# A change to a kernel

A Trainium2 kernel in Tile. Each change is traced through the code before it is run; then its result is given, and at the end why.

## The inputs

From the reference program:

~~~python
D_MODEL = 1024
BATCH = 1
SEQ = 256
DEPTH = 1
MEM_LEN = 256
MEM_HEADS = 4
MEM_HEAD_DIM = D_MODEL // MEM_HEADS
A_HEADS = 8
A_HEAD_DIM = 64
A_WIDTH = A_HEADS * A_HEAD_DIM
MOBA_BLOCK = 256
MOBA_TOPK = 3
B_HEADS = 4
B_QK_DIM = 64
B_V_DIM = 2 * B_QK_DIM
B_QK_WIDTH = B_HEADS * 2 * B_QK_DIM
B_WIDTH = B_HEADS * B_V_DIM
MIX_WIDTH = A_WIDTH + B_WIDTH
IN_WIDTH = 3 * A_WIDTH + 2 * B_QK_WIDTH + B_WIDTH
IN_SPLITS = [A_WIDTH, 2 * A_WIDTH, 3 * A_WIDTH, 3 * A_WIDTH + B_QK_WIDTH, 3 * A_WIDTH + 2 * B_QK_WIDTH]
N_ATT_HEADS = A_HEADS + B_HEADS
REL_BUCKETS = 32
REL_MAX_DIST = 128
D_FF = -(-8 * D_MODEL // (3 * 256)) * 256
Q_BLOCK = 128
EPS = 1e-6
NEG_INF = -1e30
kernel_name = "hybrid_moba_diffattn_parallel_heads"
_drawn_inputs = setup_inputs
def setup_inputs(seed: int = 0) -> dict:
    key = jax.random.key(seed)
    ks = jax.random.split(key, 24)
    f32 = jnp.float32
    def w(k, shape, fan_in):
        return jax.random.normal(k, shape, f32) * (fan_in ** -0.5)
    def gain(k, shape):
        return 1.0 + 0.02 * jax.random.normal(k, shape, f32)
    return {
        "x": jax.random.normal(ks[0], (BATCH, SEQ, D_MODEL), f32),
        "mem": jax.random.normal(ks[1], (BATCH, MEM_LEN, D_MODEL), f32),
        "mix_norm_g": gain(ks[2], (DEPTH, D_MODEL)),
        "w_in": w(ks[3], (DEPTH, D_MODEL, IN_WIDTH), D_MODEL),
        "moba_out_g": gain(ks[4], (DEPTH, A_WIDTH)),
        "diff_lambda": 0.1 * jax.random.normal(ks[5], (DEPTH, 4, B_QK_DIM), f32),
        "diff_subln_g": gain(ks[6], (DEPTH, B_V_DIM)),
        "w_out": w(ks[7], (DEPTH, MIX_WIDTH, D_MODEL), MIX_WIDTH),
        "rel_bias_table": 0.5 * jax.random.normal(ks[8], (REL_BUCKETS, N_ATT_HEADS), f32),
        "cross_norm_g": gain(ks[9], (DEPTH, D_MODEL)),
        "mem_norm_g": gain(ks[10], (DEPTH, D_MODEL)),
        "w_cq": w(ks[11], (DEPTH, D_MODEL, MEM_HEADS * MEM_HEAD_DIM), D_MODEL),
        "w_ck": w(ks[12], (DEPTH, D_MODEL, MEM_HEADS * MEM_HEAD_DIM), D_MODEL),
        "w_cv": w(ks[13], (DEPTH, D_MODEL, MEM_HEADS * MEM_HEAD_DIM), D_MODEL),
        "w_co": w(ks[14], (DEPTH, MEM_HEADS * MEM_HEAD_DIM, D_MODEL), MEM_HEADS * MEM_HEAD_DIM),
        "ffn_norm_g": gain(ks[15], (DEPTH, D_MODEL)),
        "w_gate": w(ks[16], (DEPTH, D_MODEL, D_FF), D_MODEL),
        "w_up": w(ks[17], (DEPTH, D_MODEL, D_FF), D_MODEL),
        "w_down": w(ks[18], (DEPTH, D_FF, D_MODEL), D_FF),
        "final_norm_g": gain(ks[19], (D_MODEL,)),
    }
def setup_inputs(seed=0):
    import zlib
    import numpy as np
    out = dict(_drawn_inputs(seed))
    spreads = {}
    factors = {'moba_out_g': 5.146,
     'diff_subln_g': 5.799,
     'cross_norm_g': 8.0,
     'mem_norm_g': 8.0,
     'ffn_norm_g': 4.955,
     'final_norm_g': 2.853}
    for name, (base, spread) in spreads.items():
        noise = np.random.default_rng([zlib.crc32(name.encode()), seed]).standard_normal(out[name].shape)
        drawn = base * np.exp(spread * noise) if base else spread * noise
        out[name] = __import__('jax').numpy.asarray(drawn.astype(out[name].dtype))
    for name, factor in factors.items():
        out[name] = (out[name] * factor).astype(out[name].dtype)
    return out
~~~

## The kernel

This version passes the check below. Parts that the changes do not touch are left out, as marked.

~~~python
import math
from contextlib import ExitStack
import numpy as np
import concourse.bass as bass
import concourse.tile as tile
from concourse import mybir
from concourse.masks import make_identity
from concourse._compat import with_exitstack
FT = mybir.dt.float32
FR = mybir.dt.float32r
AF = mybir.ActivationFunctionType
OP = mybir.AluOpType
AX = mybir.AxisListType
P = 128
D = 1024
S = 256
KT = D // P
FF = 2816
NFF = FF // P
EPS = 1e-6
NWARM = 6
RATE = 0.625
NEG = -1e30
LAMBDA_INIT = 0.8 - 0.6 * math.exp(0.0)
def rel_buckets():
    n = np.arange(S)
    big = np.maximum(n, 16).astype(np.float32) / np.float32(16)
    large = 16 + (np.log(big) / np.float32(math.log(128 / 16)) * np.float32(16)).astype(np.int32)
    return np.where(n < 16, n, np.minimum(large, 31))
@with_exitstack
def layer(ctx: ExitStack, tc: tile.TileContext, x, mem, mix_norm_g, w_in, moba_out_g, diff_lambda,
          diff_subln_g, w_out, rel_bias_table, cross_norm_g, mem_norm_g, w_cq, w_ck, w_cv, w_co,
          ffn_norm_g, w_gate, w_up, w_down, final_norm_g, out):
    nc = tc.nc
    ctx.enter_context(tc.manual_schedule())
    const = ctx.enter_context(tc.tile_pool(name="const", bufs=1))
    slots = ctx.enter_context(tc.tile_pool(name="slots", bufs=1))
    wpool = ctx.enter_context(tc.tile_pool(name="wpool", bufs=3))
    small = ctx.enter_context(tc.tile_pool(name="small", bufs=3))
    dram = ctx.enter_context(tc.tile_pool(name="dram", bufs=1, space=bass.MemoryType.DRAM))
    ps = ctx.enter_context(tc.tile_pool(name="ps", bufs=1, space=bass.MemoryType.PSUM))
    def slot(i, dt=FR):
        return slots.tile([P, KT, S], dt, name=f"b{i}", tag=f"b{i}")
    def acc(name="acc"):
        return ps.tile([P, 2, 256], FT, name=name, tag="acc", bufs=3)
    def att(name="att"):
        return ps.tile([P, 2, 256], FT, name=name, tag="att", bufs=3)
    def obank(name="ob"):
        return ps.tile([P, 512], FT, name=name, tag="ob", bufs=2)
    chunks = []
    def cols(w, c):
        return w[0, :, c * 256:(c + 1) * 256].rearrange("(k p) c -> p k c", p=P), (KT, 256)
    def rows(w, r, c, nk, nc_):
        return (w[0, r * P:(r + nk) * P, c * nc_:(c + 1) * nc_].rearrange("(k p) c -> p k c", p=P),
                (nk, nc_))
    for base in (0, 6):
        qk = [cols(w_in, base + i) for i in range(4)]
        chunks += [qk[0], qk[2], qk[1], qk[3]]
        v0 = 2 if base == 0 else 5
        chunks += [rows(w_in, 0, v0, 4, 512), rows(w_in, 4, v0, 4, 512)]
    chunks += [cols(w_ck, i) for i in range(4)]
# ... lines 62 to 69 left out
    NP = 4
    raws, ready = {}, {}
    state = {"dma": 0, "part": 0, "use": 0, "done": 0, "slot": 0, "credit": 0.0, "pool": ()}
    def wdma(parts=1):
        i = state["dma"]
        if i >= len(chunks):
            return
        state["dma"] = i + 1
        src, (a, b) = chunks[i]
        t = wpool.tile([P, a, b], FT, name="wr", tag="wr")
        n = a // parts
        for q in range(parts):
            nc.sync.dma_start(t[:, q * n:(q + 1) * n, :], src[:, q * n:(q + 1) * n, :])
        raws[i] = t
    held = []
    def wflush():
        while held:
            eng, l, t, h = held.pop()
            eng.tensor_tensor(l, t, h, op=OP.subtract)
    def wpart():
# ... lines 90 to 95 left out
        if q == 0:
            ready[i] = (wpool.tile([P, a, b], FR, name="wh", tag="wh"),
                        wpool.tile([P, a, b], FR, name="wl", tag="wl"))
# ... lines 99 to 102 left out
        held.append((nc.gpsimd if q in state["pool"] else nc.vector, l, t, h))
# ... lines 104 to 106 left out
    todo = {}
    def at(slot, fn, *args):
        todo.setdefault(max(slot, state["slot"] + 1), []).append((fn, args))
    def later(n, fn, *args):
        at(state["slot"] + n, fn, *args)
    def tick():
        state["slot"] += 1
        for fn, args in todo.pop(state["slot"], ()):
            fn(*args)
        use = state["use"]
        lead = state["part"] - NP * use
        state["credit"] += 0.5 if lead >= 6 or state["slot"] < 24 else 0.5625
        while state["credit"] >= 1.0:
            state["credit"] -= 1.0
            if state["part"] < NP * (state["done"] + 3):
                wpart()
    def wuse():
        i = state["use"]
        state["use"] = i + 1
        if i:
            while state["part"] < NP * (i + 1):
                wpart()
            if state["part"] == NP * (i + 1):
                wflush()
        return ready[i]
    def run(steps, done=True):
        for n, (fn, args) in enumerate(steps):
            fn(*args)
            if done and n == len(steps) - 1:
                state["done"] += 1
            tick()
    tT = const.tile([12, 32], FT, name="tT")
    nc.gpsimd.dma_start(tT, rel_bias_table.rearrange("b h -> h b"))
    gvA = const.tile([8, P], FT, name="gvA")
# ... lines 141 to 147 left out
    w0 = wpool.tile([P, wa_, wb_], FT, name="wr", tag="wr")
# ... lines 149 to 155 left out
    wdma()
    memn = slot(3, FT)
    warm = const.tile([P, 1], FT, name="warm")
    nc.vector.memset(warm, 0.0)
    nc.scalar.activation(warm, warm, AF.Exp)
    still = const.tile([P, 512], mybir.dt.bfloat16, name="still")
    nc.vector.memset(still, 0.0)
    clock = obank("clock")
    for _ in range(NWARM):
        nc.tensor.matmul(clock, still[:, 0:P], still, start=True, stop=True)
    ident = const.tile([P, P], FT, name="ident")
    make_identity(nc, ident)
    ones = const.tile([P, P], FT, name="ones")
    nc.gpsimd.memset(ones, 1.0)
    mhalf = const.tile([P, 8], FT, name="mhalf")
    nc.gpsimd.memset(mhalf, -0.5)
    gvB = const.tile([29, P], FT, name="gvB")
# ... lines 173 to 177 left out
    lp = const.tile([P, 4, 64], FT, name="lp")
    nc.sync.dma_start(lp.rearrange("p a b -> p (a b)"),
                        bass.AP(tensor=diff_lambda.tensor, offset=diff_lambda.offset,
                                ap=[[0, P], [1, 256]]))
    mixer = ExitStack()
    mx = mixer.enter_context(tc.tile_pool(name="mixer", bufs=1))
    strip = mx.tile([12, 384], FT, name="strip")
    bias = mx.tile([P, 12, 256], FT, name="bias")
# ... lines 186 to 193 left out
    strip_d = dram.tile([nr, 12, 384], FT, name="strip_d")
    nc.sync.dma_start(strip_d.rearrange("r h c -> h r c"), strip[:, None, :].to_broadcast([12, nr, 384]))
    sd = strip_d[:, :, :]
    def bias_load(h0, n):
        for q in range(P // nr):
            nc.sync.dma_start(bias[q * nr:(q + 1) * nr, h0:h0 + n, :], bass.AP(
                tensor=sd.tensor, offset=sd.offset + 127 - q * nr + 384 * h0,
                ap=[[12 * 384 - 1, nr], [384, n], [1, 256]]))
    sq = const.tile([P, D], FT, name="sq")
    gT = const.tile([P, 37], FT, name="gT")
    G_MIX, G_CROSS, G_MEM, G_FFN, G_MOBA, G_SUB = 0, 8, 16, 24, 32, 36
    def g(i):
        return gT[:, i:i + 1]
    def load_g(gv, r, n):
        gp = obank("gp")
        nc.tensor.transpose(gp[:, 0:n], gv, ident[:n, :n])
        nc.vector.tensor_copy(gT[:, r:r + n], gp[:, 0:n])
    def load_g_rest():
        load_g(gvB, 8, 29)
        nc.vector.tensor_scalar(gT[:, 36:37], gT[:, 36:37], 1.0 - LAMBDA_INIT, None, op0=OP.mult)
    def rstd(ssum, n, width, name):
        t = small.tile([P, n], FT, name=name + "v", tag=f"rv{n}")
        nc.vector.tensor_scalar(t, ssum, 1.0 / width, EPS, op0=OP.mult, op1=OP.add)
        r = const.tile([P, n], FT, name=name)
        nc.gpsimd.tensor_tensor(r, t, mhalf[:, :n], op=OP.pow)
        return r
    def row_bcast(r2, name):
        pr = obank("pr").rearrange("p (a b) -> p a b", a=2)
        for t in range(2):
            nc.tensor.transpose(pr[:, 0, t * P:(t + 1) * P], r2[:, t:t + 1].to_broadcast([P, P]), ident)
        R = const.tile([P, 1, 256], FT, name=name)
        nc.scalar.activation(R[:, 0, :], pr[:, 0, :], AF.Copy)
        return R
    def transposed(src, j, bank):
        for a in range(2):
            for t in range(2):
                nc.tensor.transpose(bank[:, a, t * P:(t + 1) * P],
                                    src[:, t, (2 * j + a) * P:(2 * j + a + 1) * P], ident)
    def split_g(dH, dL, j, srcs, gi):
        for k, a in ((2 * j, 0), (2 * j + 1, 1)):
            nc.scalar.activation(dH[:, k, :], srcs[:, a, :], AF.Copy, scale=g(gi + k))
        for k, a in ((2 * j, 0), (2 * j + 1, 1)):
            nc.vector.scalar_tensor_tensor(dL[:, k, :], srcs[:, a, :], g(gi + k), dH[:, k, :],
                                           op0=OP.mult, op1=OP.subtract)
    def split(dH, dL, src):
        nc.scalar.activation(dH, src, AF.Copy)
        nc.vector.tensor_tensor(dL, src, dH, op=OP.subtract)
    def ws(o, w, a, k, first, last):
        (h, l), (aH, aL) = w, a
        for c in range(2):
            cs = slice(c * P, (c + 1) * P)
            for q, (m, b) in enumerate(((h, aH), (h, aL), (l, aH))):
                nc.tensor.matmul(o[:, c, :], m[:, k, cs], b[:, k, :], start=first and c == 0 and q == 0,
                                 stop=last and q == 2, skip_group_check=True)
    def ws_steps(o, w, a, kts=range(KT)):
        return [(ws, (o, w, a, k, k == 0, k == KT - 1)) for k in kts]
    def as_(o, a, ka, ts, w, kw, cs, start, stop):
        (aH, aL), (h, l) = a, w
        for q, (m, b) in enumerate(((aH, h), (aL, h), (aH, l))):
            nc.tensor.matmul(o, m[:, ka, ts], b[:, kw, cs], start=start and q == 0,
                             stop=stop and q == 2, skip_group_check=True)
    def flat(t):
        return t.rearrange("p a b -> p (a b)")
    xT = const.tile([P, KT, S], FT, name="xT")
    hH, hL = slot(1), slot(2)
    h = (hH, hL)
    def x_t(j):
        b = att("xb") if j < 3 else obank("xb").rearrange("p (a b) -> p a b", a=2)
        transposed(xv, j, b)
        xs = xT[:, 2 * j:2 * j + 2, :]
        if j == 0:
            split_g(hH, hL, j, b, G_MIX)
            at(3, nc.vector.tensor_copy, xs, b)
            return
        if j % 2:
            nc.scalar.activation(xs, b, AF.Copy)
        else:
            nc.vector.tensor_copy(xs, b)
        split_g(hH, hL, j, xs, G_MIX)
    RX = {}
    def x_stats():
        ss = const.tile([P, 2], FT, name="ssx")
        for t in range(2):
            nc.scalar.activation(sq, xv[:, t, :], AF.Square, accum_out=ss[:, t:t + 1])
        RX[1] = rstd(ss, 2, D, "rx")
    def x_row():
        RX[0] = row_bcast(RX[1], "RX")
    lam = const.tile([P, 1], FT, name="lam")
    nlam = const.tile([P, 1], FT, name="nlam")
    def load_lambda():
        ls = const.tile([P, 4], FT, name="ls")
        for i in range(2):
            nc.vector.scalar_tensor_tensor(sq[:, :64], lp[:, 2 * i, :], 1.0, lp[:, 2 * i + 1, :], op0=OP.mult,
                                           op1=OP.mult, accum_out=ls[:, i:i + 1])
        nc.scalar.activation(ls[:, 2:4], ls[:, 0:2], AF.Exp)
        nc.vector.tensor_sub(lam, ls[:, 2:3], ls[:, 3:4])
        nc.vector.tensor_scalar(nlam, lam, LAMBDA_INIT, -1.0, op0=OP.add, op1=OP.mult)
    QK = {}
    KS = slot(0).rearrange("p a b -> p (a b)").rearrange("p (n c h s) -> p n c h s", n=2, c=2, h=2)
    def half(r):
        return slice(64 * r, 64 * r + 64)
    def qk_evac(o, name, is_q):
        d = mx.tile([P, 2, 256], FT, name=name, tag="q" if is_q else "k", bufs=2)
        R = RX[0].to_broadcast([P, 2, 256])
        if is_q:
            nc.vector.scalar_tensor_tensor(d, o, 0.125, R, op0=OP.mult, op1=OP.mult)
            later(1, q_high, name, d)
        else:
            nc.vector.tensor_tensor(d, o, R, op=OP.mult)
            later(1, k_high, name, d)
    def q_high(name, d):
        qs = mx.tile([P, 2, 2, P], FR, name="qs", tag="qs", bufs=2)
        for r in range(2):
            for to in (half(r), half(1 - r)):
                nc.scalar.activation(qs[to, :, r, :], d[half(r), :, P:], AF.Copy)
        later(1, q_low, name, d, qs)
    def q_low(name, d, qs):
        ql = mx.tile([P, 2, P], FR, name="ql", tag="ql", bufs=2)
        for r in range(2):
            nc.vector.tensor_tensor(ql[half(r)], d[half(r), :, P:], qs[half(r), :, r, :], op=OP.subtract)
        QK[name] = d, qs, ql
    def k_high(name, d):
        ks = KS[:, int(name[-1])]
        for r in range(2):
            nc.scalar.activation(ks[half(r), :, r, :], d[half(r)], AF.Copy)
        later(1, k_low, name, d, ks)
    def k_low(name, d, ks):
        for r in range(2):
            nc.vector.tensor_tensor(ks[half(1 - r), :, r, :], d[half(r)], ks[half(r), :, r, :], op=OP.subtract)
        QK[name] = d, ks
    def qk_chunk(name, is_q, delay=1):
        w = wuse()
        o = acc()
        run(ws_steps(o, w, h))
        later(delay, qk_evac, o, name, is_q)
    V = slot(7, FT).rearrange("p a b -> p (a b)").rearrange("p (m t c) -> p m t c", m=2, t=2)
    def as_chunks(a):
        os_ = [acc(), acc()]
        for k4 in range(2):
            w = wuse()
            run([(as_, (flat(os_[t]), a, 4 * k4 + k, slice(t * P, (t + 1) * P), w, k, slice(0, 512),
                        k4 == 0 and k == 0, k4 == 1 and k == 3)) for k in range(4) for t in range(2)])
        return os_
    def v_chunk(m):
        os_ = as_chunks(h)
        for t in range(2):
            nc.scalar.activation(V[:, m, t, :], flat(os_[t]), AF.Copy, scale=RX[1][:, t:t + 1])
    lsum = const.tile([P, 16, 2], FT, name="lsum")
    rl = const.tile([P, 16, 2], FT, name="rl")
    E, PT = {}, {}
    def logits(i, bh, q, k, c, r):
        (qT, qs, ql), (kT, ks) = QK[q], QK[k]
        rs = half(r)
        b = flat(att())
        nc.tensor.matmul(b[:, 0:P], qT[rs, c, 0:P], kT[rs, c, 0:P], start=True, stop=True)
        nc.tensor.matmul(b[:, P:3 * P], qs[:, c, r, :], ks[:, c, r, :], start=True, stop=False)
        nc.tensor.matmul(b[:, P:3 * P], ql[rs, c, :], ks[rs, c, r, :], start=False, stop=True)
        e = mx.tile([P, 384], FT, name="e", tag="e", bufs=5)
        nm = small.tile([P, 2], FT, name="nm", tag="nm", bufs=4)
        for t in range(2):
            cs = slice(t * P, t * P + (t + 1) * P)
            nc.vector.tensor_tensor_reduce(out=e[:, cs], in0=b[:, cs], in1=bias[:, bh, (1 - t) * P:256],
                                           op0=OP.add, op1=OP.min, scale=-1.0, scalar=3e38,
                                           accum_out=nm[:, t:t + 1])
        E[i] = e
        later(1, numer, i, e, nm)
    def numer(i, e, nm):
        for t in range(2):
            cs = slice(t * P, t * P + (t + 1) * P)
            nc.scalar.activation(e[:, cs], e[:, cs], AF.Exp, bias=nm[:, t:t + 1], scale=-1.0,
                                 accum_out=lsum[:, i, t:t + 1])
    def p_t(i):
        e = E.pop(i)
        b = flat(att())
        for q in range(3):
            nc.tensor.transpose(b[:, q * P:(q + 1) * P], e[:, q * P:(q + 1) * P], ident)
        PT[i] = mx.tile([P, 384], FT, name="pt", tag="pt", bufs=8)
        nc.scalar.activation(PT[i], b[:, 0:384], AF.Copy)
    def pv(i, m, key, w):
        pt, v, o = PT.pop(i), V[:, m], O[key]
        hd = i if key == "a" else (i - 8) // 2
        cs = slice(hd * w, hd * w + w)
        nc.tensor.matmul(o[0][:, cs], pt[:, 0:P], v[:, 0, cs], start=True, stop=True)
        nc.tensor.matmul(o[1][:, cs], pt[:, P:2 * P], v[:, 0, cs], start=True, stop=False)
        nc.tensor.matmul(o[1][:, cs], pt[:, 2 * P:3 * P], v[:, 1, cs], start=False, stop=True)
    def diff_mix(hd):
        i0, i1 = 8 + 2 * hd, 9 + 2 * hd
        e0, e1 = E[i0], E.pop(i1)
        c = rl[:, i1, :]
        nc.vector.reciprocal(rl[:, i0:i1 + 1, :], lsum[:, i0:i1 + 1, :])
        nc.vector.scalar_tensor_tensor(c, c, nlam, lsum[:, i0, :], op0=OP.mult, op1=OP.mult)
        for t in range(2):
            cs = slice(t * P, t * P + (t + 1) * P)
            nc.vector.scalar_tensor_tensor(e0[:, cs], e1[:, cs], c[:, t:t + 1], e0[:, cs],
                                           op0=OP.mult, op1=OP.add)
    on = slot(6, FT).rearrange("p a b -> p (a b)").rearrange("p (m t c) -> p m t c", m=2, t=2)
    O = {}
    ssa = const.tile([P, 2], FT, name="ssa")
    def moba_norm(t):
        if t == 0:
            nc.vector.reciprocal(rl[:, 0:8, :], lsum[:, 0:8, :])
        nc.vector.tensor_tensor(on[:, 0, t, :].rearrange("p (h d) -> p h d", d=64),
                                O["a"][t].rearrange("p (h d) -> p h d", d=64),
                                rl[:, 0:8, t:t + 1].to_broadcast([P, 8, 64]), op=OP.mult)
        later(1, lambda: nc.scalar.activation(sq[:, :512], on[:, 0, t, :], AF.Square, accum_out=ssa[:, t:t + 1]))
    def moba_rstd():
        O["ra"] = rstd(ssa, 2, 512, "ra")
    def moba_scale():
        for t in range(2):
            nc.vector.tensor_scalar(on[:, 0, t, :], on[:, 0, t, :], O["ra"][:, t:t + 1], None, op0=OP.mult)
    ssb = const.tile([P, 2, 4], FT, name="ssb")
    rd = const.tile([P, 2, 4], FT, name="rd")
    def diff_stats(t):
        for hd in range(4):
            nc.scalar.activation(sq[:, :P], O["b"][t][:, hd * P:(hd + 1) * P], AF.Square,
                                 accum_out=ssb[:, t, hd:hd + 1])
    def diff_rstd():
        for t in range(2):
            nc.vector.tensor_copy(rd[:, t, :], rl[:, 8:16:2, t])
        nc.vector.tensor_tensor(ssb, ssb, rd, op=OP.mult)
        nc.vector.tensor_tensor(ssb, ssb, rd, op=OP.mult)
        O["rb"] = rstd(ssb.rearrange("p a b -> p (a b)"), 8, P, "rb")
    def diff_scale():
        nc.vector.tensor_tensor(rd.rearrange("p a b -> p (a b)"), rd.rearrange("p a b -> p (a b)"), O["rb"],
                                op=OP.mult)
        for t in range(2):
            nc.vector.tensor_tensor(on[:, 1, t, :].rearrange("p (h d) -> p h d", d=P),
                                    O["b"][t].rearrange("p (h d) -> p h d", d=P),
                                    rd[:, t, :, None].to_broadcast([P, 4, P]), op=OP.mult)
    M = {}
    def mix_t(e2):
        if "mix" not in M:
            M["mix"] = (slot(1), slot(2))
        mixH, mixL = M["mix"]
        bank = att()
        for a in range(2):
            e = 2 * e2 + a
            for t in range(2):
                nc.tensor.transpose(bank[:, a, t * P:(t + 1) * P],
                                    on[:, e // 4, t, (e % 4) * P:(e % 4 + 1) * P], ident)
        for a in range(2):
            e = 2 * e2 + a
            gi = g(G_MOBA + e) if e < 4 else g(G_SUB)
            nc.scalar.activation(mixH[:, e, :], bank[:, a, :], AF.Copy, scale=gi)
        for a in range(2):
            e = 2 * e2 + a
            gi = g(G_MOBA + e) if e < 4 else g(G_SUB)
            nc.vector.scalar_tensor_tensor(mixL[:, e, :], bank[:, a, :], gi, mixH[:, e, :],
                                           op0=OP.mult, op1=OP.subtract)
    memv = flat(memn).rearrange("p (t c) -> p t c", t=2)
    def mem_load():
        nc.sync.dma_start(memv, mem[0].rearrange("(t p) c -> p t c", p=P))
    ssm = const.tile([P, 2], FT, name="ssm")
    def mem_stats(t):
        nc.scalar.activation(sq, memv[:, t, :], AF.Square, accum_out=ssm[:, t:t + 1])
    def mem_rstd():
        M["r"] = rstd(ssm, 2, D, "rm")
    def mem_scale(t):
        nc.vector.tensor_scalar(memv[:, t, :], memv[:, t, :], M["r"][:, t:t + 1], None, op0=OP.mult)
    m = (slot(4), slot(5))
    def mem_t(j):
        bank = att()
        transposed(memv, j, bank)
        split_g(*m, j, bank, G_MEM)
    at(9, x_stats)
    at(20, x_row)
    at(13, load_g_rest)
# ... lines 461 to 465 left out
    for i in range(8):
        at(28 + 4 * i, logits, i, i, f"qa{i // 4}", f"ka{i // 4}", i // 2 % 2, i % 2)
        at(34 + 4 * i, p_t, i)
        at((51, 52, 53, 54, 56, 59, 63, 67)[i], pv, i, 0, "a", 64)
    for t in range(2):
# ... lines 471 to 474 left out
    def heads(key):
        O[key] = [obank("oh"), obank("oh")]
    at(50, heads, "a")
    at(98, moba_norm, 0)
# ... lines 479 to 486 left out
    at(102, heads, "b")
    for hd in range(4):
        at((76, 80, 93, 97)[hd], diff_mix, hd)
        at((80, 84, 97, 101)[hd], p_t, 8 + 2 * hd)
        at((104, 105, 106, 107)[hd], pv, 8 + 2 * hd, 1, "b", P)
    for t in range(2):
        at(110 + t, diff_stats, t)
# ... lines 494 to 501 left out
    x_t(1)
    state["pool"] = (2, 3)
    for _ in range(3):
        wpart()
        wflush()
    for _ in range(NWARM // 2):
        nc.tensor.matmul(clock, still[:, 0:P], still, start=True, stop=True)
    state["credit"] = -3.0
    def pool_share(*q):
        state["pool"] = q
    at(1, x_t, 2)
    at(2, x_t, 3)
    at(2, pool_share)
    qk_chunk("qa0", True, 13)
    qk_chunk("ka0", False, 6)
    qk_chunk("qa1", True)
    qk_chunk("ka1", False)
    v_chunk(0)
    qk_chunk("qb0", True)
    qk_chunk("kb0", False)
    qk_chunk("qb1", True)
    qk_chunk("kb1", False)
    v_chunk(1)
    KH, KL = slot(0), slot(3)
    for c in range(4):
        w = wuse()
        o = acc()
        run(ws_steps(o, w, m))
        split(KH[:, 2 * c:2 * c + 2, :], KL[:, 2 * c:2 * c + 2, :], o)
    mixer.close()
    late = ctx.enter_context(tc.tile_pool(name="late", bufs=1))
    cross = ExitStack()
    cx = cross.enter_context(tc.tile_pool(name="cross", bufs=1))
    def cross_ops():
        return tuple(cx.tile([P, KT, S], FR, name="c" + n, tag="c" + n) for n in "HL")
    gfin = late.tile([P, D], FT, name="gfin")
    at(400, lambda: nc.gpsimd.dma_start(gfin, bass.AP(
        tensor=final_norm_g.tensor, offset=final_norm_g.offset, ap=[[0, P], [1, D]])))
    VH, VL = (flat(slot(i)).rearrange("p (t c) -> p t c", t=2) for i in (6, 7))
    def mem_v(c):
        os_ = as_chunks(m)
        for t in range(2):
            split(VH[:, t, c * 512:(c + 1) * 512], VL[:, t, c * 512:(c + 1) * 512], flat(os_[t]))
    mem_v(0)
    def pair(a, evac, by_k=False, late_kts=(6, 7)):
        w0, w1 = wuse(), wuse()
        o = [acc(), acc()]
        early = [k for k in range(KT) if k not in late_kts]
        if by_k:
            run([st for k in early for i, w in enumerate((w0, w1)) for st in ws_steps(o[i], w, a, [k])],
                done=False)
        else:
            for i, w in enumerate((w0, w1)):
                run(ws_steps(o[i], w, a, early), done=False)
        for i, w in enumerate((w0, w1)):
            run(ws_steps(o[i], w, a, late_kts))
            evac(i, o[i])
    def single(a, evac, i):
        w = wuse()
        o = acc()
        run(ws_steps(o, w, a))
        evac(i, o)
    def residual(sqacc, dH, dL, gi):
        def evac(i, o):
            xs = xT[:, 2 * i:2 * i + 2, :]
            nc.vector.tensor_tensor(xs, o, xs, op=OP.add)
            split_g(dH, dL, i, xs, gi)
            if i == 0:
                nc.scalar.activation(sqacc, xs, AF.Square)
                return
            s2 = late.tile([P, 2, 256], FT, name="s2", tag="s2", bufs=2)
            nc.scalar.activation(s2, xs, AF.Square)
            nc.vector.tensor_tensor(sqacc, sqacc, s2, op=OP.add)
            if i == 3:
                nc.vector.tensor_tensor(sqacc[:, 0, :], sqacc[:, 0, :], sqacc[:, 1, :], op=OP.add)
        return evac
    def token_rstd(sqacc, name):
        b = att()
        for t in range(2):
            nc.tensor.matmul(b[:, 0, 2 * t:2 * t + 2], sqacc[:, 0, t * P:(t + 1) * P], ones[:, 0:2],
                             start=True, stop=True)
        c = small.tile([P, 2], FT, name="tr", tag="tr", bufs=2)
        nc.vector.tensor_copy(c, b[:, 0, 0:4:2])
        return rstd(c, 2, D, name)
    h2 = cross_ops()
    sqa = const.tile([P, 2, 256], FT, name="sqa")
    ev = residual(sqa, *h2, G_CROSS)
    for i in range(4):
        single(M["mix"], ev, i)
    q2 = (slot(1), slot(2))
    def q_evac(i, o):
        split(q2[0][:, 2 * i:2 * i + 2, :], q2[1][:, 2 * i:2 * i + 2, :], o)
    r1s = const.tile([P, 2], FT, name="r1s")
    def cross_rstd():
        r1 = token_rstd(sqa, "r1")
        nc.vector.tensor_scalar(r1s, r1, 1.0 / 16.0, None, op0=OP.mult)
    lc = const.tile([P, 4, 2], FT, name="lc")
    PC, PS = {}, {}
    def cross_logits(hd):
        b = att()
        for t in range(2):
            n = 0
            for kt in (2 * hd, 2 * hd + 1):
                for a, k in ((q2[0], KH), (q2[1], KH), (q2[0], KL)):
                    nc.tensor.matmul(b[:, t, :], a[:, kt, t * P:(t + 1) * P], k[:, kt, :],
                                     start=n == 0, stop=n == 5)
                    n += 1
        nm = small.tile([P, 2], FT, name="nmc", tag="nmc", bufs=4)
        nc.vector.tensor_reduce(nm, b, axis=AX.X, op=OP.max, negate=True)
        nc.vector.tensor_tensor(nm, nm, r1s, op=OP.mult)
        later(1, cross_numer, hd, b, nm)
    def cross_numer(hd, b, nm):
        e = cx.tile([P, 2, 256], FT, name="ec", tag="ec", bufs=3)
        for t in range(2):
            nc.scalar.activation(e[:, t, :], b[:, t, :], AF.Exp, bias=nm[:, t:t + 1],
                                 scale=r1s[:, t:t + 1], accum_out=lc[:, hd, t:t + 1])
        later(1, cross_norm, hd, e)
    def cross_norm(hd, e):
        rc = small.tile([P, 2], FT, name="rc", tag="rc", bufs=4)
        nc.vector.reciprocal(rc, lc[:, hd, :])
        for t in range(2):
            nc.vector.tensor_scalar(e[:, t, :], e[:, t, :], rc[:, t:t + 1], None, op0=OP.mult)
        PC[hd] = e
    def cross_t(hd):
        e = PC.pop(hd)
        b = att()
        for mt in range(2):
            for t in range(2):
                nc.tensor.transpose(b[:, mt, t * P:(t + 1) * P], e[:, t, mt * P:(mt + 1) * P], ident)
        PS[hd] = (cx.tile([P, 2, 256], FR, name="pH", tag="pH", bufs=3),
                  cx.tile([P, 2, 256], FR, name="pL", tag="pL", bufs=3))
        split(*PS[hd], b)
    oT = []
    def cross_pv(hd):
        if not oT:
            oT.extend(cross_ops())
        pH, pL = PS.pop(hd)
        o = obank("oc").rearrange("p (a b) -> p a b", a=2)
        for dv in range(2):
            cs = slice(hd * 256 + dv * P, hd * 256 + (dv + 1) * P)
            n = 0
            for mt in range(2):
                for v, p_ in ((VH, pH), (VH, pL), (VL, pH)):
                    nc.tensor.matmul(o[:, dv, :], v[:, mt, cs], p_[:, mt, :], start=n == 0, stop=n == 5)
                    n += 1
        split(oT[0][:, 2 * hd:2 * hd + 2, :], oT[1][:, 2 * hd:2 * hd + 2, :], o)
    later(7, cross_rstd)
    for n, fn, hd in ((19, cross_logits, 0), (22, cross_logits, 1), (25, cross_t, 0), (27, cross_t, 1),
                      (28, cross_logits, 2), (34, cross_t, 2), (35, cross_pv, 0), (37, cross_logits, 3),
                      (39, cross_pv, 1), (43, cross_t, 3), (51, cross_pv, 2), (53, cross_pv, 3)):
        later(n, fn, hd)
    pair(h2, q_evac)
    single(h2, q_evac, 2)
    single(h2, q_evac, 3)
    mem_v(1)
    h3 = (slot(1), slot(2))
    sqb = const.tile([P, 2, 256], FT, name="sqb")
    ev = residual(sqb, *h3, G_FFN)
    pair(oT, ev, True)
    for i in (2, 3):
        single(oT, ev, i)
    cross.close()
    ff = ctx.enter_context(tc.tile_pool(name="ff", bufs=1))
    aHs = [slot(3), slot(4), slot(6)]
    aLs = [slot(5), slot(7), ff.tile([P, 6, S], FR, name="aL")]
    def act(j):
        k = 2 * j % KT
        return aHs[2 * j // KT][:, k:k + 2, :], aLs[2 * j // KT][:, k:k + 2, :]
    R2 = {}
    def glu(j, og, ou):
        R = R2[0].to_broadcast([P, 2, 256])
        t1 = ff.tile([P, 2, 256], FT, name="t1", tag="t1", bufs=2)
        sg = ff.tile([P, 2, 256], FT, name="sg", tag="sg", bufs=2)
        ag = ff.tile([P, 2, 256], FT, name="ag", tag="ag", bufs=2)
        nc.vector.tensor_tensor(t1, og, R, op=OP.mult)
        nc.scalar.activation(sg, t1, AF.Silu)
        nc.vector.tensor_tensor(sg, sg, R, op=OP.mult)
        nc.vector.tensor_tensor(ag, ou, sg, op=OP.mult)
        split(*act(j), ag)
    def ffn_rstd():
        R2[1] = token_rstd(sqb, "r2")
    def ffn_row():
        R2[0] = row_bcast(R2[1], "R2")
    x2n = slot(0, FT)
    x2v = flat(x2n).rearrange("p (t c) -> p t c", t=2)
    def x2_t(i):
        b = obank("xb")
        for q in range(4):
            t, k = divmod(i * 4 + q, KT)
            nc.tensor.transpose(b[:, q * P:(q + 1) * P], xT[:, k, t * P:(t + 1) * P], ident)
        nc.scalar.activation(flat(x2n)[:, i * 512:(i + 1) * 512], b, AF.Copy)
    later(10, ffn_rstd)
    later(15, ffn_row)
    box = []
    pair(h3, lambda i, o: box.append(o))
    glu(0, *box)
    for j in range(1, NFF // 2):
        og, ou = acc(), att()
        if j <= 4:
            later(5, x2_t, j - 1)
        for o in (og, ou):
            w = wuse()
            run(ws_steps(o, w, h3))
        glu(j, og, ou)
    ys = [{0: flat(acc("y")), 512: flat(acc("y"))},
          {0: flat(att("y")), 512: flat(att("y")), 768: obank("y")}]
    PIECES = (((0, 512), (512, 512)), ((0, 512), (512, 256), (768, 256)))
    nd = NFF // 2
    ssf = const.tile([P, 6], FT, name="ssf")
    def down(w, j, t, lo, n, ks=range(2)):
        o = ys[t][lo][:, 0:n]
        for k in ks:
            as_(o, act(j), k, slice(t * P, (t + 1) * P), w, k, slice(lo, lo + n),
                j == 0 and k == 0, j == nd - 1 and k == 1)
    z = ff.tile([P, 2, D], FT, name="z")
    part = const.tile([P, 4], FT, name="part")
    def fin_sum(t, i, lo, n):
        xs = x2v[:, t, lo:lo + n]
        ss = ssf[:, 3 * t + i:3 * t + i + 1]
        nc.vector.tensor_tensor(xs, ys[t][lo][:, 0:n], xs, op=OP.add)
        nc.scalar.activation(sq[:, :n], xs, AF.Square, accum_out=ss)
        nc.vector.tensor_tensor(z[:, t, lo:lo + n], xs, gfin[:, lo:lo + n], op=OP.mult)
        if i == 0:
            nc.vector.tensor_scalar(part[:, 0:1], ss, 1.0 / D, EPS, op0=OP.mult, op1=OP.add)
        else:
            nc.vector.scalar_tensor_tensor(part[:, i:i + 1], ss, 1.0 / D, part[:, i - 1:i], op0=OP.mult,
                                           op1=OP.add)
    def fin_out(t, n):
        rf = const.tile([P, 1], FT, name=f"rf{t}")
        nc.gpsimd.tensor_tensor(rf, part[:, n - 1:n], mhalf[:, 0:1], op=OP.pow)
        for c, (lo, hi) in enumerate(((0, 320), (320, 640), (640, 1024))):
            zs = z[:, t, lo:hi]
            if c < 2:
                nc.vector.tensor_scalar(zs, zs, rf, None, op0=OP.mult)
                nc.sync.dma_start(out[0, t * P:(t + 1) * P, lo:hi], zs)
            else:
                nc.scalar.activation(zs, zs, AF.Copy, scale=rf)
                nc.scalar.dma_start(out[0, t * P:(t + 1) * P, lo:hi], zs)
    for j in range(nd - 2):
        w = wuse()
        run([(down, (w, j, t, lo, n, [k])) for k in range(2) for t in range(2) for lo, n in PIECES[t]])
# ... lines 743 to 751 left out
_INS = ['x', 'mem', 'mix_norm_g', 'w_in', 'moba_out_g', 'diff_lambda', 'diff_subln_g', 'w_out',
        'rel_bias_table', 'cross_norm_g', 'mem_norm_g', 'w_cq', 'w_ck', 'w_cv', 'w_co', 'ffn_norm_g',
        'w_gate', 'w_up', 'w_down', 'final_norm_g']
_OUTS = [((1, 256, 1024), 'float32')]
def kernel(**inputs):
# ... lines 757 to 763 left out
    for name in _INS:
        a = _np.ascontiguousarray(inputs[name])
        arrays[f"in_{name}_dram"] = a
        args.append(nc.dram_tensor(f"in_{name}_dram", a.shape, _mybir.dt.from_np(a.dtype),
                                   kind="ExternalInput").ap())
    for i, (shape, dtype) in enumerate(_OUTS):
        dt = _mybir.dt.from_np(_np.dtype(dtype))
        args.append(nc.dram_tensor(f"out_{i}_dram", shape, dt, kind="ExternalOutput").ap())
# ... lines 772 to 776 left out
~~~

## The check

Each version is built for the chip and then run in the instruction-level simulator with its race detector on. The run must end, and the outputs must be finite and agree with the reference within bounds. A version can fail by a data race, a semaphore race, a deadlock, NaN or inf, wrong values, a read of memory that it has not written, or a refusal by the build. The simulator fills memory that was never written with NaN and refuses most reads of bytes that still belong to an earlier tile. Tile gives a tile its slot at its first write; tiles of one tag take their slots in the order in which the code first writes them, while other ready work may be reordered; a deadlock over slots is found when the kernel is built.

## Change 1, to the kernel above

~~~diff
--- before.py
+++ after.py
@@ -19,7 +19,6 @@
 NFF = FF // P
 EPS = 1e-6
 NWARM = 6
-RATE = 0.625
 NEG = -1e30
 LAMBDA_INIT = 0.8 - 0.6 * math.exp(0.0)
 def rel_buckets():
@@ -39,12 +38,18 @@
     small = ctx.enter_context(tc.tile_pool(name="small", bufs=3))
     dram = ctx.enter_context(tc.tile_pool(name="dram", bufs=1, space=bass.MemoryType.DRAM))
     ps = ctx.enter_context(tc.tile_pool(name="ps", bufs=1, space=bass.MemoryType.PSUM))
+    banks = ExitStack()
+    pa = banks.enter_context(tc.tile_pool(name="pa", bufs=1, space=bass.MemoryType.PSUM))
     def slot(i, dt=FR):
         return slots.tile([P, KT, S], dt, name=f"b{i}", tag=f"b{i}")
+    def dual(i):
+        return slots.tile([P, KT, 2, S], FR, name=f"d{i}", tag=f"d{i}")
+    def parts(d):
+        return d[:, :, 0, :], d[:, :, 1, :]
     def acc(name="acc"):
-        return ps.tile([P, 2, 256], FT, name=name, tag="acc", bufs=3)
+        return pa.tile([P, 2, 512], FT, name=name, tag="acc", bufs=2)
     def att(name="att"):
-        return ps.tile([P, 2, 256], FT, name=name, tag="att", bufs=3)
+        return pa.tile([P, 2, 256], FT, name=name, tag="att", bufs=2)
     def obank(name="ob"):
         return ps.tile([P, 512], FT, name=name, tag="ob", bufs=2)
     chunks = []
@@ -160,7 +165,7 @@
     nc.scalar.activation(warm, warm, AF.Exp)
     still = const.tile([P, 512], mybir.dt.bfloat16, name="still")
     nc.vector.memset(still, 0.0)
-    clock = obank("clock")
+    clock = acc("clock")[:, 0, :]
     for _ in range(NWARM):
         nc.tensor.matmul(clock, still[:, 0:P], still, start=True, stop=True)
     ident = const.tile([P, P], FT, name="ident")
@@ -239,14 +244,24 @@
         nc.scalar.activation(dH, src, AF.Copy)
         nc.vector.tensor_tensor(dL, src, dH, op=OP.subtract)
     def ws(o, w, a, k, first, last):
-        (h, l), (aH, aL) = w, a
+        h, l = w
         for c in range(2):
             cs = slice(c * P, (c + 1) * P)
-            for q, (m, b) in enumerate(((h, aH), (h, aL), (l, aH))):
-                nc.tensor.matmul(o[:, c, :], m[:, k, cs], b[:, k, :], start=first and c == 0 and q == 0,
-                                 stop=last and q == 2, skip_group_check=True)
+            nc.tensor.matmul(o[:, c, :], h[:, k, cs], flat(a[:, k]), start=first, stop=last,
+                             skip_group_check=True)
+            nc.tensor.matmul(o[:, c, 0:256], l[:, k, cs], a[:, k, 0, :], start=False, stop=last,
+                             skip_group_check=True)
     def ws_steps(o, w, a, kts=range(KT)):
         return [(ws, (o, w, a, k, k == 0, k == KT - 1)) for k in kts]
+    def halves(o):
+        return o[:, :, 0:256], o[:, :, 256:512]
+    def add_halves(s, o):
+        nc.scalar.activation(s, o[:, :, 256:512], AF.Copy)
+        nc.vector.tensor_tensor(s, o[:, :, 0:256], s, op=OP.add)
+    def whole(o, pool):
+        s = pool.tile([P, 2, 256], FT, name="whole", tag="whole", bufs=2)
+        add_halves(s, o)
+        return s
     def as_(o, a, ka, ts, w, kw, cs, start, stop):
         (aH, aL), (h, l) = a, w
         for q, (m, b) in enumerate(((aH, h), (aL, h), (aH, l))):
@@ -255,10 +270,10 @@
     def flat(t):
         return t.rearrange("p a b -> p (a b)")
     xT = const.tile([P, KT, S], FT, name="xT")
-    hH, hL = slot(1), slot(2)
-    h = (hH, hL)
+    h = dual(0)
+    hH, hL = parts(h)
     def x_t(j):
-        b = att("xb") if j < 3 else obank("xb").rearrange("p (a b) -> p a b", a=2)
+        b = att("xb") if j < 2 else obank("xb").rearrange("p (a b) -> p a b", a=2)
         transposed(xv, j, b)
         xs = xT[:, 2 * j:2 * j + 2, :]
         if j == 0:
@@ -295,11 +310,12 @@
     def qk_evac(o, name, is_q):
         d = mx.tile([P, 2, 256], FT, name=name, tag="q" if is_q else "k", bufs=2)
         R = RX[0].to_broadcast([P, 2, 256])
+        add_halves(d, o)
         if is_q:
-            nc.vector.scalar_tensor_tensor(d, o, 0.125, R, op0=OP.mult, op1=OP.mult)
+            nc.vector.scalar_tensor_tensor(d, d, 0.125, R, op0=OP.mult, op1=OP.mult)
             later(1, q_high, name, d)
         else:
-            nc.vector.tensor_tensor(d, o, R, op=OP.mult)
+            nc.vector.tensor_tensor(d, d, R, op=OP.mult)
             later(1, k_high, name, d)
     def q_high(name, d):
         qs = mx.tile([P, 2, 2, P], FR, name="qs", tag="qs", bufs=2)
@@ -328,16 +344,17 @@
         later(delay, qk_evac, o, name, is_q)
     V = slot(7, FT).rearrange("p a b -> p (a b)").rearrange("p (m t c) -> p m t c", m=2, t=2)
     def as_chunks(a):
-        os_ = [acc(), acc()]
+        o = acc()
+        os_ = [o[:, t, :] for t in range(2)]
         for k4 in range(2):
             w = wuse()
-            run([(as_, (flat(os_[t]), a, 4 * k4 + k, slice(t * P, (t + 1) * P), w, k, slice(0, 512),
+            run([(as_, (os_[t], parts(a), 4 * k4 + k, slice(t * P, (t + 1) * P), w, k, slice(0, 512),
                         k4 == 0 and k == 0, k4 == 1 and k == 3)) for k in range(4) for t in range(2)])
         return os_
     def v_chunk(m):
         os_ = as_chunks(h)
         for t in range(2):
-            nc.scalar.activation(V[:, m, t, :], flat(os_[t]), AF.Copy, scale=RX[1][:, t:t + 1])
+            nc.scalar.activation(V[:, m, t, :], os_[t], AF.Copy, scale=RX[1][:, t:t + 1])
     lsum = const.tile([P, 16, 2], FT, name="lsum")
     rl = const.tile([P, 16, 2], FT, name="rl")
     E, PT = {}, {}
@@ -423,8 +440,8 @@
     M = {}
     def mix_t(e2):
         if "mix" not in M:
-            M["mix"] = (slot(1), slot(2))
-        mixH, mixL = M["mix"]
+            M["mix"] = dual(0)
+        mixH, mixL = parts(M["mix"])
         bank = att()
         for a in range(2):
             e = 2 * e2 + a
@@ -450,11 +467,11 @@
         M["r"] = rstd(ssm, 2, D, "rm")
     def mem_scale(t):
         nc.vector.tensor_scalar(memv[:, t, :], memv[:, t, :], M["r"][:, t:t + 1], None, op0=OP.mult)
-    m = (slot(4), slot(5))
+    m = dual(1)
     def mem_t(j):
         bank = att()
         transposed(memv, j, bank)
-        split_g(*m, j, bank, G_MEM)
+        split_g(*parts(m), j, bank, G_MEM)
     at(9, x_stats)
     at(20, x_row)
     at(13, load_g_rest)
@@ -487,7 +504,7 @@
     at(102, heads, "b")
     for hd in range(4):
         at((76, 80, 93, 97)[hd], diff_mix, hd)
-        at((80, 84, 97, 101)[hd], p_t, 8 + 2 * hd)
+        at((82, 86, 99, 101)[hd], p_t, 8 + 2 * hd)
         at((104, 105, 106, 107)[hd], pv, 8 + 2 * hd, 1, "b", P)
     for t in range(2):
         at(110 + t, diff_stats, t)
@@ -527,13 +544,15 @@
         w = wuse()
         o = acc()
         run(ws_steps(o, w, m))
-        split(KH[:, 2 * c:2 * c + 2, :], KL[:, 2 * c:2 * c + 2, :], o)
+        s = sq[:, c % 2 * 512:(c % 2 + 1) * 512].rearrange("p (a b) -> p a b", a=2)
+        add_halves(s, o)
+        split(KH[:, 2 * c:2 * c + 2, :], KL[:, 2 * c:2 * c + 2, :], s)
     mixer.close()
     late = ctx.enter_context(tc.tile_pool(name="late", bufs=1))
     cross = ExitStack()
     cx = cross.enter_context(tc.tile_pool(name="cross", bufs=1))
     def cross_ops():
-        return tuple(cx.tile([P, KT, S], FR, name="c" + n, tag="c" + n) for n in "HL")
+        return cx.tile([P, KT, 2, S], FR, name="cd", tag="cd")
     gfin = late.tile([P, D], FT, name="gfin")
     at(400, lambda: nc.gpsimd.dma_start(gfin, bass.AP(
         tensor=final_norm_g.tensor, offset=final_norm_g.offset, ap=[[0, P], [1, D]])))
@@ -541,11 +560,11 @@
     def mem_v(c):
         os_ = as_chunks(m)
         for t in range(2):
-            split(VH[:, t, c * 512:(c + 1) * 512], VL[:, t, c * 512:(c + 1) * 512], flat(os_[t]))
+            split(VH[:, t, c * 512:(c + 1) * 512], VL[:, t, c * 512:(c + 1) * 512], os_[t])
     mem_v(0)
-    def pair(a, evac, by_k=False, late_kts=(6, 7)):
+    def pair(a, evac, by_k=False, late_kts=(6, 7), new=acc):
         w0, w1 = wuse(), wuse()
-        o = [acc(), acc()]
+        o = [new(), new()]
         early = [k for k in range(KT) if k not in late_kts]
         if by_k:
             run([st for k in early for i, w in enumerate((w0, w1)) for st in ws_steps(o[i], w, a, [k])],
@@ -564,7 +583,8 @@
     def residual(sqacc, dH, dL, gi):
         def evac(i, o):
             xs = xT[:, 2 * i:2 * i + 2, :]
-            nc.vector.tensor_tensor(xs, o, xs, op=OP.add)
+            for part in halves(o):
+                nc.vector.tensor_tensor(xs, part, xs, op=OP.add)
             split_g(dH, dL, i, xs, gi)
             if i == 0:
                 nc.scalar.activation(sqacc, xs, AF.Square)
@@ -576,20 +596,21 @@
                 nc.vector.tensor_tensor(sqacc[:, 0, :], sqacc[:, 0, :], sqacc[:, 1, :], op=OP.add)
         return evac
     def token_rstd(sqacc, name):
-        b = att()
-        for t in range(2):
-            nc.tensor.matmul(b[:, 0, 2 * t:2 * t + 2], sqacc[:, 0, t * P:(t + 1) * P], ones[:, 0:2],
+        b = obank("tr")
+        for t in range(2):
+            nc.tensor.matmul(b[:, 2 * t:2 * t + 2], sqacc[:, 0, t * P:(t + 1) * P], ones[:, 0:2],
                              start=True, stop=True)
         c = small.tile([P, 2], FT, name="tr", tag="tr", bufs=2)
-        nc.vector.tensor_copy(c, b[:, 0, 0:4:2])
+        nc.vector.tensor_copy(c, b[:, 0:4:2])
         return rstd(c, 2, D, name)
     h2 = cross_ops()
     sqa = const.tile([P, 2, 256], FT, name="sqa")
-    ev = residual(sqa, *h2, G_CROSS)
+    ev = residual(sqa, *parts(h2), G_CROSS)
     for i in range(4):
         single(M["mix"], ev, i)
-    q2 = (slot(1), slot(2))
+    q2 = parts(dual(0))
     def q_evac(i, o):
+        o = whole(o, cx)
         split(q2[0][:, 2 * i:2 * i + 2, :], q2[1][:, 2 * i:2 * i + 2, :], o)
     r1s = const.tile([P, 2], FT, name="r1s")
     def cross_rstd():
@@ -634,7 +655,8 @@
     oT = []
     def cross_pv(hd):
         if not oT:
-            oT.extend(cross_ops())
+            oT.append(cross_ops())
+            oT.extend(parts(oT[0]))
         pH, pL = PS.pop(hd)
         o = obank("oc").rearrange("p (a b) -> p a b", a=2)
         for dv in range(2):
@@ -644,7 +666,7 @@
                 for v, p_ in ((VH, pH), (VH, pL), (VL, pH)):
                     nc.tensor.matmul(o[:, dv, :], v[:, mt, cs], p_[:, mt, :], start=n == 0, stop=n == 5)
                     n += 1
-        split(oT[0][:, 2 * hd:2 * hd + 2, :], oT[1][:, 2 * hd:2 * hd + 2, :], o)
+        split(oT[1][:, 2 * hd:2 * hd + 2, :], oT[2][:, 2 * hd:2 * hd + 2, :], o)
     later(7, cross_rstd)
     for n, fn, hd in ((19, cross_logits, 0), (22, cross_logits, 1), (25, cross_t, 0), (27, cross_t, 1),
                       (28, cross_logits, 2), (34, cross_t, 2), (35, cross_pv, 0), (37, cross_logits, 3),
@@ -654,30 +676,44 @@
     single(h2, q_evac, 2)
     single(h2, q_evac, 3)
     mem_v(1)
-    h3 = (slot(1), slot(2))
+    h3 = dual(0)
     sqb = const.tile([P, 2, 256], FT, name="sqb")
-    ev = residual(sqb, *h3, G_FFN)
-    pair(oT, ev, True)
+    ev = residual(sqb, *parts(h3), G_FFN)
+    pair(oT[0], ev, True)
     for i in (2, 3):
-        single(oT, ev, i)
+        single(oT[0], ev, i)
     cross.close()
+    banks.close()
+    pf = ctx.enter_context(tc.tile_pool(name="pf", bufs=1, space=bass.MemoryType.PSUM))
     ff = ctx.enter_context(tc.tile_pool(name="ff", bufs=1))
-    aHs = [slot(3), slot(4), slot(6)]
-    aLs = [slot(5), slot(7), ff.tile([P, 6, S], FR, name="aL")]
+    a0, a1 = (flat(slot(i)).rearrange("p (k s) -> p k s", s=S) for i in (3, 6))
+    d1 = dual(1).rearrange("p a b s -> p (a b) s")
+    aHs = [a0, a1, d1[:, 0:KT]]
+    aLs = [d1[:, KT:2 * KT], slot(7), ff.tile([P, 6, S], FR, name="aL")]
     def act(j):
         k = 2 * j % KT
         return aHs[2 * j // KT][:, k:k + 2, :], aLs[2 * j // KT][:, k:k + 2, :]
     R2 = {}
-    def glu(j, og, ou):
-        R = R2[0].to_broadcast([P, 2, 256])
-        t1 = ff.tile([P, 2, 256], FT, name="t1", tag="t1", bufs=2)
+    hs = ff.tile([P, KT, 2, S], FR, name="hs")
+    def fac(name="fac"):
+        return pf.tile([P, 2, 512], FT, name=name, tag="fac", bufs=3)
+    def scale_h(i):
+        t = ff.tile([P, 2, 256], FT, name="hx", tag="hx")
+        nc.vector.tensor_tensor(t, xT[:, 2 * i:2 * i + 2, :], R2[0].to_broadcast([P, 2, 256]), op=OP.mult)
+        split_g(*parts(hs), i, t, G_FFN)
+    def gate_evac(o, scaled):
+        t = whole(o, ff)
+        if not scaled:
+            nc.vector.tensor_tensor(t, t, R2[0].to_broadcast([P, 2, 256]), op=OP.mult)
         sg = ff.tile([P, 2, 256], FT, name="sg", tag="sg", bufs=2)
-        ag = ff.tile([P, 2, 256], FT, name="ag", tag="ag", bufs=2)
-        nc.vector.tensor_tensor(t1, og, R, op=OP.mult)
-        nc.scalar.activation(sg, t1, AF.Silu)
-        nc.vector.tensor_tensor(sg, sg, R, op=OP.mult)
-        nc.vector.tensor_tensor(ag, ou, sg, op=OP.mult)
-        split(*act(j), ag)
+        nc.scalar.activation(sg, t, AF.Silu)
+        if not scaled:
+            nc.vector.tensor_tensor(sg, sg, R2[0].to_broadcast([P, 2, 256]), op=OP.mult)
+        return sg
+    def up_evac(j, o, sg):
+        t = whole(o, ff)
+        nc.vector.tensor_tensor(t, t, sg, op=OP.mult)
+        split(*act(j), t)
     def ffn_rstd():
         R2[1] = token_rstd(sqb, "r2")
     def ffn_row():
@@ -692,19 +728,25 @@
         nc.scalar.activation(flat(x2n)[:, i * 512:(i + 1) * 512], b, AF.Copy)
     later(10, ffn_rstd)
     later(15, ffn_row)
+    for i in range(4):
+        later(17 + 3 * i, scale_h, i)
     box = []
-    pair(h3, lambda i, o: box.append(o))
-    glu(0, *box)
+    pair(h3, lambda i, o: box.append(o), new=fac)
+    up_evac(0, box[1], gate_evac(box[0], False))
     for j in range(1, NFF // 2):
-        og, ou = acc(), att()
         if j <= 4:
             later(5, x2_t, j - 1)
-        for o in (og, ou):
+        a, scaled = (h3, False) if j == 1 else (hs, True)
+        for side in range(2):
             w = wuse()
-            run(ws_steps(o, w, h3))
-        glu(j, og, ou)
-    ys = [{0: flat(acc("y")), 512: flat(acc("y"))},
-          {0: flat(att("y")), 512: flat(att("y")), 768: obank("y")}]
+            o = fac()
+            run(ws_steps(o, w, a))
+            if side == 0:
+                sg = gate_evac(o, scaled)
+            else:
+                up_evac(j, o, sg)
+    y0, y1 = fac("y"), fac("y")
+    ys = [{0: y0[:, 0, :], 512: y0[:, 1, :]}, {0: y1[:, 0, :], 512: y1[:, 1, :], 768: obank("y")}]
     PIECES = (((0, 512), (512, 512)), ((0, 512), (512, 256), (768, 256)))
     nd = NFF // 2
     ssf = const.tile([P, 6], FT, name="ssf")
~~~

### Trace

1. Hunks in order.
   - `RATE` removed.
   - `pa` PSUM pool added. `acc` becomes `[P, 2, 512]` with `bufs=2` (before: `[P, 2, 256]`, 3). `att` goes from 3 to 2. New `dual`/`parts`.
   - `clock` moves from `ob` to `acc`.
   - `ws` streams 512 columns per bank plus a 256-column low pass. New `halves`, `add_halves`, `whole`.
   - `h` becomes tag d0; `x_t(2)` uses `obank`.
   - `qk_evac` adds the halves first. `as_chunks` uses one `acc`.
   - `mix`, `q2` and `h3` use d0; `m` uses d1.
   - `p_t` times move from 80, 84, 97 to 82, 86, 99.
   - KH/KL staged through `sq`; `cross_ops` is one `cd` tile.
   - `token_rstd` uses `obank`.
   - FFN: `banks` closed, pool `pf` with `fac` ×3, scaled `hs`, `gate_evac`/`up_evac`, new `ys`.

2. PSUM space. A bank is 2 KiB per partition and there are 8. First phase: `acc` 2 × 4 KiB = 4 banks, `att` 2, `ob` 2, total 8. After `banks.close()`: `fac` 3 × 2 = 6, `ob` 2, total 8. It fits exactly.

3. `ws` flags. `o[:, c, :]` is 512 fp32, one full bank for each c. `start=first` on c=0 and on c=1 clears different banks. The Trainium skill's PSUM page says the first flagged matmul clears bits over its whole bank only, so c=1 leaves c=0 alone. The low pass has `start=False` and adds into columns 0:256, whose bits the 512-wide matmul has just set. Columns 0:256 hold h·aH + l·aH and 256:512 hold h·aL; their sum is the earlier three-term product. `flat(a[:, k])` is `[P, 512]`. Closed.

4. `add_halves`. ScalarE copies the high half to SBUF, then VectorE adds one PSUM and one SBUF input, which respects the one-PSUM-input rule. In `qk_evac`, `d` is written before its in-place scaling.

5. Life of the `acc` buffers, in order of first write: `clock`, qa0, ka0, qa1, ka1, and so on. With `bufs=2`, clock = A, qa0 = B, ka0 = A (clock is last written by the `NWARM // 2` loop, before qa0), and qa1 = B. So qa1 needs qa0's last reader to be done.
   - When is qa0 read? `state["slot"]` is 0 before `qk_chunk("qa0", True, 13)`: the start-up calls `wpart` and `wflush` directly, neither of which can be seen to tick, and `at(1, x_t, 2)` follows them.
   - `run(ws_steps(o, w, h))` has 8 steps, each with one `tick()`, so the slot is 8 at its end. `later(13, qk_evac, ...)` puts qa0's evacuation at slot 21.
   - `qk_chunk("ka0", False, 6)` covers slots 9 to 16; its evacuation is at slot 22.
   - `qk_chunk("qa1", True)` then calls `acc()` and issues its first matmul with the slot at 16, before tick 17.

6. Can slot 21's evacuation run before that matmul? `qk_evac` for qa0 is emitted in the tick that ends qa1's fifth step. It uses `R = RX[0].to_broadcast([P, 2, 256])`, and `RX[0]` is set by `at(20, x_row)`. `x_row` calls `row_bcast`, which issues `nc.tensor.transpose(...)` into `pr`. Those transposes come after qa1's matmuls k = 0 to 3 on the TensorE queue.
   - The queue therefore holds qa1's first matmul (needs buffer B), then the transposes for RX.
   - Buffer B is released only after `add_halves(d, o)` of qa0, emitted at slot 21.
   - The Trainium skill's tensor-engine page says only LDWEIGHTS can be pulled ahead; MATMULs start in program order. A PE transpose is a MATMUL.

7. Is the RX dependence needed for the release? In the changed `qk_evac`, `add_halves` reads `o` without RX, so the PSUM reads alone do not wait for the transposes. The step 6 link through RX is thus not by itself the cycle for buffer B. What remains is code order on VectorE and ScalarE. Qa0's ScalarE copy at slot 21 follows `R[:, 0, :]`'s ScalarE copy of `pr` from slot 20. That copy needs the PE transposes, which sit behind the blocked matmul. So the chain is: qa1 matmul → qa0 `add_halves` → earlier ScalarE copy in `row_bcast` → transposes → qa1 matmul. It is closed on in-order queues.

8. Would the builder move work past the block? The kernel enters `tc.manual_schedule()`, whose name and the whole slot table suggest code order is kept. Were ready work freely reordered, the transposes could overtake qa1, and the cycle would dissolve. The printed text does not settle this fully. The previous version did not meet the question: with three `acc` buffers, qa0, ka0 and qa1 each had their own, and the fourth, ka1, was first written at slot 24, after 21 and 22.

9. Other buffers cut to two. `att`: x_t(0)'s copy at slot 3 frees its bank, and x_t(1) holds the other only to its split. `logits` frees in its own slot; `cross_logits` frees one slot later (19/20, 22/23, 28/29, 37/38), and `cross_t` falls between. `v_chunk` takes a single `acc` while the preceding k chunk awaits `later(1)`, so two suffice. Only the 13 and 6 delays outlast the next allocation.

10. SBUF tags. b1, b2, b4, b5 (32 KiB) become d0 and d1 (32 KiB). `late` 8192 + `ff` (aL 6144, hs 16384, hx 2048, whole 4096, sg 4096, z 8192 = 40960) = 49152. wpool is 73728 and slots 65536. Printed const, padded to 32 B, is about 23776 and small 640. The sum is 212832 against about 208 KiB. It only just fits on the printed tiles; tiles in left-out lines could tip it, but these cannot be formed here. The mixer phase, at 48128 for its printed tiles, is smaller.

11. Reuse of d0, d1, cd. `oT`'s `cross_ops()` is first written at relative slot 35. `h2` is last read at 16 + 8 + 8 = 32. `d1` is rewritten by `act(0)` after `mem_v(1)`. `aLs[0]` is `d1[:, 8:16]` for j 0–3 and `aHs[2]` is `d1[:, 0:8]` for j 8–10, disjoint. No fault.

12. FFN scaling. `ffn_row` is at 15 and `scale_h` at 17, 20, 23, 26; `hs` is first read at j = 2, after 16 + 16 = 32 slots. For j ≥ 2 the gate and up paths both carry R2 already; for j ≤ 1 both are scaled by hand through `t` and `sg`. Values agree. The three `fac` buffers turn over after immediate evacuation.

13. Weighing. Arithmetic, bank count and the later tile reuse hold. The SBUF margin is thin at best on the printed lines. The fault expected first is qa1's first write waiting on a PSUM buffer whose reader is emitted five steps later, behind TensorE work queued after that very matmul. In code order this is certain, and a slot cycle of this kind should be found at build time. The doubt is whether the builder reorders around it. Forecast: deadlock.

Verdict before the run: it deadlocks (chance of passing: 15 in 100).

### Result

The version deadlocked.

~~~text
DeadlockException: Deadlock detected!
Tile acc_353 (needed by I-354, InstMatmult from kernel.py::250) is waiting for a slot of tag 'acc' (without tag= or offset=, a tile's tag is its name) of pool 'pa' (bufs=2); all of that tag's slots are held by acc_217, acc_287.
Tile wr_421 (needed by I-422, InstDMACopy from kernel.py::87) is waiting for a slot of tag 'wr' (without tag= or offset=, a tile's tag is its name) of pool 'wpool' (bufs=3); all of that tag's slots are held by wr_211, wr_284, wr_350.
If the tiles on a line above must be live at the same time, raise bufs= for their tag or give some of them another tag.
  line 814, in kernel: with _tile.TileContext(nc) as tc:
~~~

## Trying a fix

Step 5 found this: acc_353 is qa1's output, and acc_217 and acc_287, qa0's and ka0's, hold both 'acc' buffers of pool 'pa'. The repair must read each bank one slot after its chunk, leaving only the scaling by `RX` at the delays 13 and 6.

~~~diff
--- before.py
+++ after.py
@@ -308,8 +308,6 @@
     def half(r):
         return slice(64 * r, 64 * r + 64)
-    def qk_evac(o, name, is_q):
-        d = mx.tile([P, 2, 256], FT, name=name, tag="q" if is_q else "k", bufs=2)
+    def qk_evac(d, name, is_q):
         R = RX[0].to_broadcast([P, 2, 256])
-        add_halves(d, o)
         if is_q:
             nc.vector.scalar_tensor_tensor(d, d, 0.125, R, op0=OP.mult, op1=OP.mult)
@@ -342,5 +340,7 @@
         o = acc()
         run(ws_steps(o, w, h))
-        later(delay, qk_evac, o, name, is_q)
+        d = mx.tile([P, 2, 256], FT, name=name, tag="q" if is_q else "k", bufs=2)
+        later(1, add_halves, d, o)
+        later(delay, qk_evac, d, name, is_q)
     V = slot(7, FT).rearrange("p a b -> p (a b)").rearrange("p (m t c) -> p m t c", m=2, t=2)
     def as_chunks(a):
~~~

`add_halves` now reads qa0 at slot 9 and ka0 at slot 17, each before the first matmul of the chunk that takes its buffer, after slots 16 and 24. Where the delay is 1, list order keeps the addition before the scaling. No tile is added, and the `q` and `k` tags keep two buffers. The wr_421 line should go with the blocked queue. The remaining risk is the thin SBUF margin and unprinted schedule lines. Chance of passing: 80 in 100.

The patched version passed the check.

The pass confirms that the buffer cycle is gone and that no second fault showed; the patched version was not run on a chip. It cures the fault and keeps two `acc` buffers. "must read each bank one slot after its chunk" is too strong: a read of qa0 by slot 16 would do, and ka0's at 22 already precedes ka1's first write. That narrower patch was not tried.

## Why change 1 failed

The deciding rule, which the message and the repair bear out: under code order, the reader that frees a slot must not wait, directly or through the queues, for the write that needs the slot or for work queued behind that write. Before the change, three slots protected the delays 13 and 6: the fourth tile, ka1, was first written at slot 24, after the evacuations at 21 and 22.

On a chip. The build stops while the instructions are being ordered, so no program exists and nothing reaches a chip.

On a chip. The build stops while the instructions are being ordered, so no program exists and nothing reaches a chip.

The trace in hindsight. The forecast was right. Steps 5 to 7 decided it: slots 16, 20 and 21 recount correctly, and step 7 rightly moved the dependence from `RX` to queue order.

Step 9 is false in "Only the 13 and 6 delays outlast the next allocation". A `later(1)` evacuation does too: qa1's comes at slot 25, after ka1's first write at 24. With two buffers the next allocation but one matters, and there only the 13 fails: ka0's evacuation at 22 precedes ka1's write at 24. Step 9 is also wrong that `x_t(1)` holds its bank to its split: for j = 1 `split_g` reads `xs`, so the ScalarE copy into `xs` is the bank's last reader. Neither slip touches the forecast.

Step 8's doubt about reordering is settled by the message. Step 10's space sum, 212832 of about 208 KiB, recounts on the printed tiles but left the unprinted ones open. The patched version adds and drops no tile and passes, which settles that doubt.

To carry over. When a change cuts the buffers of a tag in a manually scheduled kernel, set each tile's last use against the first write of the tile that takes over its slot, and follow the queues that this last use stands in.
